# A change to a kernel

A Trainium2 kernel in raw Bass. Each change is traced through the code before it is run; then its result is given, and at the end why.

## The inputs

From the reference program:

~~~python
D_MODEL = 1024
BATCH = 1
SEQ = 512
DEPTH = 4
N_MIXERS = 3
D_FF = 4 * D_MODEL
Q_BLOCK = 128
ROPE_BASE = 10000.0
EPS = 1e-6
NEG_INF = -1e30
MLA_HEADS = 8
MLA_Q_RANK = 256
MLA_KV_RANK = 128
MLA_NOPE = 128
MLA_ROPE = 64
MLA_V = 128
SB_HEADS = 16
SB_HEAD_DIM = D_MODEL // SB_HEADS
RET_HEADS = 4
RET_KEY_DIM = D_MODEL // RET_HEADS
RET_VAL_DIM = 2 * D_MODEL // RET_HEADS
RET_CHUNK = 128
N_MLA_LAYERS = (DEPTH + 2) // 3
N_SB_LAYERS = (DEPTH + 1) // 3
N_RET_LAYERS = DEPTH // 3
DEPTH_2 = 1
HEAD_DIM = 64
ROPE_DIMS = HEAD_DIM // 4
ROPE_THETA = 500000.0
NORM_EPS = 1e-6
NEG_INF_2 = -1e30
NSA_HEADS = 8
NSA_KV_GROUPS = 2
NSA_Q_PER_KV = NSA_HEADS // NSA_KV_GROUPS
CMP_BLOCK = 32
CMP_STRIDE = 16
CMP_HIDDEN = 256
SLC_BLOCK = 64
SLC_TOPN = 16
FORCE_SCORE = 1e3
WIN = 512
NSA_QBLOCK = 64
DIL_PATTERNS = ((128, 1), (512, 4), (2048, 16))
DIL_GROUPS = len(DIL_PATTERNS)
DIL_HEADS_PER_GROUP = 4
DIL_WIDTH = DIL_HEADS_PER_GROUP * HEAD_DIM
DIL_BLOCK = 128
def setup_inputs(seed=0):
    out = dict(first_inputs(seed))
    for name, value in second_inputs(seed + 1).items():
        if name != "x":
            out[name + "_2"] = value
    return out
def setup_inputs(seed=0):
    import zlib
    import numpy as np
    out = dict(_drawn_inputs(seed))
    spreads = {}
    factors = {'mla_q_norm': 4.087,
     'ret_gn_g': 2.841,
     'norm1_g_2': 5.163,
     'nsa_q_norm_2': 8.0,
     'nsa_k_norm_2': 8.0,
     'cmp_pe_k_2': 8.0,
     'cmp_pe_v_2': 7.553,
     'dil_q_norm_2': 8.0,
     'dil_k_norm_2': 8.0,
     'norm2_g_2': 13.544}
    for name, (base, spread) in spreads.items():
        noise = np.random.default_rng([zlib.crc32(name.encode()), seed]).standard_normal(out[name].shape)
        drawn = base * np.exp(spread * noise) if base else spread * noise
        out[name] = __import__('jax').numpy.asarray(drawn.astype(out[name].dtype))
    for name, factor in factors.items():
        out[name] = (out[name] * factor).astype(out[name].dtype)
    return out
~~~

## The kernel

This version passes the check below. Parts that the changes do not touch are left out, as marked.

~~~python
from collections import Counter, namedtuple
from contextlib import ExitStack
import numpy as np
import concourse.bass as bass
from concourse import mybir
T = 512
D = 1024
P = 128
C = D // P
TB = T // P
FF = 4 * D
LAYERS = 4
# ... lines 13 to 21 left out
NSA_H, NSA_G, HD = 8, 2, 64
N_CMP = (T - 32) // 16 + 1
# ... lines 24 to 28 left out
BLOCK = 16
SPARSE = 128
# ... lines 31 to 53 left out
ARENA = 52
# ... lines 55 to 87 left out
def slots_of(stage):
    return {"mla": 4 + 1 + 1 + 3 + 8, "sb": 32, "ret": 64, "ffn": 64,
            "nsa": 20 + 4 + 8 + 1 + 4 + 1 + 16 + 6 + 8, "peer": 8 + 256}[stage[0]]
STICK = (((0, 3, 0), (0, 1, P)), ((1, 3, 0), (1, 1, P)), ((0, 2, 0), (1, 2, 2 * P)), ((0, 0, 0),), ((1, 0, 0),))
PAIR = len(STICK)
MERGE_ORDER = tuple(range(5, 16)) + tuple(range(5))
MERGE_EARLY = 10
# ... lines 95 to 100 stand in the diff
    ACT, ALU, AX = mybir.ActivationFunctionType, mybir.AluOpType, mybir.AxisListType
    n_slots = sum(slots_of(s) for s in stages)
    ctx = ExitStack()
    with ctx:
# ... lines 105 to 111 left out
        arena = rows[:, 0:ARENA, :]
        y = rows[:, ARENA:ARENA + C, :]
        rinv = rows[:, ARENA + C, :]
        tmp = rows[:, ARENA + C + 1, :]
# ... lines 116 to 126 left out
        gates = scalars[:, 11 * C:11 * C + TB * 24].rearrange("p (a n) -> p a n", a=TB)
        same = sb("same", [P, 8 * E2_PART], f16)
# ... lines 129 to 135 left out
        lat = sb("lat", [P, 6, TB])
        kv_root, q_root, kv_inv, q_inv, q_neg, row_bias = (lat[:, i, :] for i in range(6))
        ps = ctx.enter_context(nc.psum_tensor("ps", [P, 8, T], f32))
        ident, rot_mla, rot_nsa, window = (mat[:, i, :] for i in range(4))
# ... lines 140 to 145 left out
        arena16 = arena[:, :, :].bitcast(f16).rearrange("p c (a t) -> p c a t", a=2)
# ... lines 147 to 153 left out
        def v(name, i=0, n=1):
            return vec[:, VEC_AT[name] + i:VEC_AT[name] + i + n]
        def const(kind, name):
            at = PHASE_OFFSET.get(kind, 0)
            for k, w in PHASE_WIDTHS[kind].items():
                if k == name:
                    return pc[:, at:at + w]
                at += w
            raise KeyError(name)
# ... lines 163 to 223 left out
        s_score = sem("scores")
        s_masked = sem("masked")
        s_prob = sem("exponentials")
        s_normed = sem("probs")
        s_pt = sem("probs_transposed")
        s_ptc = sem("probs_copied")
        s_pv = sem("mixed_values")
        s_o = sem("head_out")
# ... lines 232 to 280 left out
        def mla_rows():
            rows = []
            for hd in range(MLA_H):
                half = slice(64 * (hd % 2), 64 * (hd % 2) + 64)
                for qb in range(TB):
                    q = slice(qb * P, qb * P + P)
                    n = (qb + 1) * P
                    products = [(arena[:, hd, q], arena[:, 12 + hd, 0:n]),
                                (arena[half, 8 + hd // 2, q], arena[half, 28, 0:n])]
                    values = [(P, arena[:, 20 + 2 * kb:22 + 2 * kb, :]
                               .rearrange("p a t -> p (a t)")[:, hd * P:hd * P + P]) for kb in range(qb + 1)]
                    mask = const("mla", "causal")[:, (TB - 1 - qb) * P:T]
                    rows.append(Row([Seg(products, n, mask, values)], None, None, hd, qb, True, True,
                                    arena16[:, hd] if qb == TB - 1 else None, 0, P))
            return rows
# ... lines 296 to 324 stand in the diff
                for qb in range(TB):
                    q = slice(qb * P, qb * P + P)
                    n = (qb + 1) * P
                    pair = []
                    for odd in range(2):
                        half = slice(64 * odd, 64 * odd + 64)
                        segs = []
# ... lines 332 to 340 left out
        cmp_k = arena[:, 48, 0:32]
        cmp_v = arena[:, 48, 64:192]
        cmp_h = arena[:, 48, 192:192 + 8 * 32].rearrange("p (a c) -> p a c", a=8)
        def nat(kb):
            return arena[:, 20 + 2 * kb:22 + 2 * kb, :].rearrange("p a t -> p (a t)")
# ... lines 346 to 390 left out
        def column(cols, k):
# ... lines 392 to 406 left out
                             [arena[:, 46, :], arena[:, 47, :], arena[:, 49, :]],
                             [arena[:, 50, :], arena[:, 51, :], arena[:, 6, :]]], 1, None)
        def probs(places, i):
            return places.probs[i % len(places.probs)]
# ... lines 411 to 417 stand in the diff
        def _(sp):
            def one(n, freed):
                if n >= RING:
                    sp.wait_ge(freed, n - RING + 1)
# ... lines 422 to 447 left out
            def late(c):
# ... lines 449 to 490 left out
        def _(pool):
            def weights_low(j, loops=0):
                pool.wait_ge(s_whigh, loops + (j + 1))
                nc.gpsimd.tensor_tensor(halves[:, j % RING, 1, :], ring[:, j % RING, :], halves[:, j % RING, 0, :],
                                        ALU.subtract).then_inc(s_wlow, 1)
# ... lines 496 to 511 left out
            for n, stage in enumerate(stages):
# ... lines 513 to 522 left out
                if stage[0] == "sb":
                    lows(done, end + 24 + AHEAD)
                    done = end + 24 + AHEAD
                    for n in range(SB_H // 2 * PAIR):
                        pool.wait_ge(s_logh, n + 1)
                        pair = stick_log16[:, PAIR * (n // PAIR % 2) + n % PAIR]
# ... lines 529 to 571 left out
        def _(pe):
# ... lines 573 to 601 left out
            def token_norms(place, inverse=mean_inv):
                seen["minv"] += 1
                pe.wait_ge(s_minv, seen["minv"])
                for tb in range(TB):
                    mm = nc.tensor.matmul(ps[:, place, tb * P:tb * P + P], inverse[:, tb:tb + 1].to_broadcast([P, P]),
                                          ident, start=True, stop=True)
# ... lines 608 to 688 left out
            def row_blocks(rows, places, late):
# ... lines 690 to 693 left out
                for i in range(len(rows) + lag + 2):
# ... lines 695 to 704 left out
                    if lag <= i < len(rows) + lag:
# ... lines 706 to 710 left out
                        for sg in r.segs:
# ... lines 712 to 714 left out
                            src = probs(places, i - lag)
# ... lines 716 to 721 left out
                    if i >= lag + 2:
# ... lines 723 to 729 left out
                        pt = turned(places, i - lag - 2)
                        todo = [(s, kb, nk, va) for s, sg in enumerate(r.segs) for kb, (nk, va) in enumerate(sg.values)]
# ... lines 732 to 824 left out
            def stick_breaking():
# ... lines 826 to 831 left out
                def logits(p, units, head=0):
# ... lines 833 to 836 left out
                    def score(u, c, kb, at):
                        half = slice(64 * c, 64 * c + 64)
# ... lines 839 to 861 left out
                def suffix(p, u):
                    pe.wait_ge(s_logl, PAIR * p + max(u, 2) + 1)
                    b = ps[:, (PAIR * p + u) % 6, :]
                    todo = [(suffix16, at, part) for c, kb, at in STICK[u] for part in logs(p, c, kb)]
# ... lines 866 to 871 left out
                def mixed(p):
                    pe.wait_ge(s_stick, PAIR * p + PAIR)
                    if p >= 2:
                        pe.wait_ge(s_o, p - 1 + seen["group"])
# ... lines 876 to 882 left out
                    mm.then_inc(s_pv, 1)
# ... lines 884 to 902 left out
                pe.wait_ge(s_o, seen["group"])
                linear([arena16[:, k] for k in range(C)], 8, after=output_norm)
            def retention():
                input_norm(h)
                for hd in range(RET_H):
# ... lines 908 to 911 left out
                    for kb in range(TB):
# ... lines 913 to 919 left out
                        mm.then_inc(s_score, 1)
# ... lines 921 to 924 left out
                    for m in range(4):
                        n = seen["rv"]
                        if n >= 2:
                            pe.wait_ge(s_o, seen["group"] - 1)
                        for kb in range(TB):
                            mm = nc.tensor.matmul(ps[:, 6 + n % 2, kb * P:T],
                                                  arena[:, 20 + kb, m * P:m * P + P],
                                                  arena[:, 28 + kb, 0:T - kb * P],
                                                  start=(kb == 0), stop=(kb == TB - 1), skip_group_check=True)
                        mm.then_inc(s_pv, 1)
                        seen["rv"] += 1
                        seen["group"] += 1
                    sum_squares([y[:, 4 + k, :] for k in range(4)])
                wait(s_gated, "gated", RET_H * 4)
                linear([arena16[:, k] for k in range(16)], 8, after=output_norm)
            def pair_rows(pairs, places, fill):
                lag, n = places.lag, len(pairs)
# ... lines 942 to 948 stand in the diff
                                if g >= 3:
                                    pe.wait_ge(s_masked, base_mask + g - 2)
                                a, b = sg.products[0]
                                nc.tensor.matmul(ps[:, g % 3, 0:sg.keys], a, b, start=True, stop=True)\
# ... lines 953 to 966 stand in the diff
                                src = probs(places, 2 * (i - lag) + c)
                                lo = T // 2 * c if shared else 0
                                for kb, (nk, _) in enumerate(row.segs[s].values):
                                    mm = nc.tensor.transpose(
                                        ps[0:nk, 3 + (g - base_pt) % 2, lo + kb * P:lo + kb * P + P],
                                        src[:, at + kb * P:at + kb * P + nk], ident)
                                if c or not shared:
                                    mm.then_inc(s_pt, 1)
                                    seen["pt"] += 1
                            at += pair[0].segs[s].keys
# ... lines 977 to 982 stand in the diff
                        seen["ptc"] += 1 if narrow(pair) else 2 * len(pair[0].segs)
                        pe.wait_ge(s_ptc, seen["ptc"])
                        todo = [(s, kb) for s, sg in enumerate(pair[0].segs) for kb in range(len(sg.values))]
                        for k, (s, kb) in enumerate(todo):
                            for c, row in enumerate(pair):
                                nk, va = row.segs[s].values[kb]
                                pt = turned(places, 2 * (i - lag - 1) + c)[s]
# ... lines 990 to 1000 stand in the diff
                first = seen["tile"]
                def stat(m):
                    if m in unit_rows:
                        u = unit_rows.index(m)
# ... lines 1005 to 1055 left out
                for kind in range(2):
                    for m in range(2):
                        linear(inputs, 1)
                        some_turns(1)
# ... lines 1060 to 1069 stand in the diff
                        some_turns(1)
                        linear(inputs, 1)
                linear(inputs, 1)
                w = ring[:, slot(), :]
                b = bank()
                pe.wait_ge(s_evac, compressed)
                for g in range(NSA_G):
                    for m in range(2):
                        mm = nc.tensor.matmul(b[64 * g:64 * g + 64, 0:N_CMP], w[:, 64 * m:64 * m + 64],
# ... lines 1079 to 1139 left out
            def experts():
# ... lines 1141 to 1149 left out
                for kind, m in head_order()[2:]:
                    if kind == "q":
                        linear([h16[:, k] for k in range(C)], m + 1, begun=m)
                    else:
                        pe.wait_ge(s_evac, t0 + head_tiles(("q", m)))
                        for c in range(2):
                            b = bank()
                            half = slice(64 * c, 64 * c + 64)
# ... lines 1158 to 1271 left out
        def _(act):
# ... lines 1273 to 1373 left out
            def row_blocks(rows, places):
                base_row, base_pv = seen["row"], seen["pv"]
                gi = 0
                lag = places.lag
                for i in range(len(rows) + lag + 3):
                    if i < len(rows):
                        r = rows[i]
                        keys = sum(sg.keys for sg in r.segs)
                        buf = probs(places, i)[:, 0:keys]
# ... lines 1383 to 1451 left out
            def ffn(with_ada):
# ... lines 1453 to 1455 left out
                with act.Fori(0, FF // P // 8) as i:
                    for j in range(8):
# ... lines 1458 to 1469 left out
                        nc.scalar.activation(hidden[:, bass.ds(i * 8 + j, 1), 0, :]
                                             .rearrange("p o t -> p (o t)"), relu, ACT.Copy).then_inc(s_hid, 1)
# ... lines 1472 to 1492 left out
            def stick_breaking():
# ... lines 1494 to 1500 left out
                def softplus(p, u):
                    n = PAIR * p + u
                    buf = stick_e[n % 4]
                    act.wait_ge(s_zc, n + 1)
                    nc.scalar.activation(buf, buf, ACT.Exp).then_inc(s_ac, 1)
                    seen["ac"] += 1
                    act.wait_ge(s_ac, seen["ac"])
                    nc.scalar.activation(buf, buf, ACT.Ln, bias=1.0).then_inc(s_sp, 1)
                def weights(p, u):
                    if u == 0 and p >= 2:
                        act.wait_ge(s_pv, seen["pv"] + p - 1)
# ... lines 1512 to 1514 left out
                for p in range(SB_H // 2 + 1):
# ... lines 1516 to 1525 left out
                    if p:
                        act.wait_ge(s_pv, seen["pv"] + p)
                        nc.scalar.activation(arena16[:, p - 1, 0], ps[:, 6 + (p - 1) % 2, :], ACT.Copy).then_inc(s_oh, 1)
# ... lines 1529 to 1533 left out
            def tokens_copy(dst, tb):
# ... lines 1535 to 1538 left out
                nc.scalar.activation(dst, ps[:, t % LIN_BANKS, :], ACT.Copy, scale=1.0 / W_SCALE).then_inc(s_evac, 1)
            def retention():
# ... lines 1541 to 1543 left out
                for hd in range(RET_H):
# ... lines 1545 to 1548 left out
                    if hd:
                        act.wait_ge(s_gated, 4 * hd)
                    for m in range(4):
                        weighted(arena[:, 24 + m, :], 1, func=ACT.Silu)
                    for m in range(4):
                        seen["pv"] += 1
                        act.wait_ge(s_pv, seen["pv"])
                        b = ps[:, 6 + m % 2, :]
                        square(y[:, 4 + m, :], b)
                        nc.scalar.activation(y[:, m, :], b, ACT.Copy).then_inc(s_o, 1)
                    rms(rinv, 2 * D // RET_H)
                seen["rot"] += 4 * RET_H
                output(2)
            def pair_rows(pairs, places, between):
                lag, n = places.lag, len(pairs)
# ... lines 1564 to 1570 stand in the diff
                            act.wait_ge(s_masked, seen["mask"] + 2 * len(row.segs) - 1 + c)
                            nc.scalar.activation(buf, buf, ACT.Exp, scale=-1.0, bias=small[:, at % 8:at % 8 + 1],
                                                 accum_out=small[:, 8 + at % 8:9 + at % 8]).then_inc(s_prob, 1)
                        seen["mask"] += 2 * len(pairs[i][0].segs)
                    if lag <= i < n + lag:
# ... lines 1576 to 1582 stand in the diff
                            nc.scalar.activation(
                                turned_pair(places, i - lag)[0:nk, :, 0:width],
# ... lines 1585 to 1591 stand in the diff
                                nk, width = row.segs[s].values[0][0], P * len(row.segs[s].values)
                                nc.scalar.activation(turned(places, 2 * (i - lag) + c)[s][0:nk, 0:width],
# ... lines 1594 to 1604 stand in the diff
                act.wait_ge(s_gains, 3)
                feed(seen["used"] + AHEAD)
                for m in range(20):
                    b = tile(1)
# ... lines 1609 to 1645 left out
                nc.scalar.activation(y[:, 7, 0:N_CMP], b[:, 0:N_CMP], ACT.Square, scale=1.0 / W_SCALE).then_inc(s_sq, 1)
# ... lines 1647 to 1682 left out
            def experts():
# ... lines 1684 to 1750 left out
                for f in range(FOLD):
                    half = slice(f * SPARSE, (f + 1) * SPARSE)
# ... lines 1753 to 1805 left out
        def _(dve):
            seen = Counter()
            def link(ins):
                seen["vd"] += 1
                ins.then_inc(s_vd, 1)
                dve.wait_ge(s_vd, seen["vd"])
# ... lines 1812 to 1814 left out
            def mul(out_, a, b):
                return nc.vector.tensor_tensor(out_, a, b, ALU.mult)
            def add(out_, a, b):
                return nc.vector.tensor_tensor(out_, a, b, ALU.add)
# ... lines 1819 to 2033 left out
            def angles(inv, parts=(0, 1)):
# ... lines 2035 to 2038 left out
                for i in parts:
# ... lines 2040 to 2044 left out
                    src = y[:, 0, :]
                    for part in TWO_PI:
                        link(nc.vector.scalar_tensor_tensor(out=r, in0=k, scalar=-part, in1=src, op0=ALU.mult,
                                                            op1=ALU.add))
                        src = r
# ... lines 2050 to 2056 left out
            def row_blocks(rows, places, between):
                base_row, base_pt = seen["row"], seen["pt"]
                done_pt = []
                gi = 0
                lag = places.lag
                for i in range(len(rows) + lag + 4):
                    if i < len(rows):
# ... lines 2064 to 2068 left out
                        buf = probs(places, i)
# ... lines 2070 to 2086 left out
                    if 1 <= i < len(rows) + 1:
                        r = rows[i - 1]
                        keys = sum(sg.keys for sg in r.segs)
                        buf = probs(places, i - 1)[:, 0:keys]
                        total = small[:, 4 + (i - 1) % 4:5 + (i - 1) % 4]
                        inv = small[:, 8 + (i - 1) % 4:9 + (i - 1) % 4]
# ... lines 2093 to 2100 left out
            def mla():
                first = seen["mla"] == 0
                for k, name in enumerate(("q_norm", "q_norm", "kv_norm")):
                    own = latent_gains[k]
# ... lines 2105 to 2153 left out
            def ffn(with_ada):
# ... lines 2155 to 2171 left out
                if with_ada:
                    for n in range(ADA_PIECES):
# ... lines 2174 to 2176 left out
                        nc.vector.tensor_tensor(ada_low[:, piece], ada_sum[:, piece], ada_high[:, piece],
                                                ALU.subtract).then_inc(s_adal, 1)
# ... lines 2179 to 2191 left out
            def ada_groups(m):
                for g in (2 * m - 2, 2 * m - 1):
                    seen["adag"] += 1
                    dve.wait_ge(s_adag, seen["adag"])
                    own = tmp.rearrange("p (a n) -> p a n", n=P)
                    diagonal = ident.rearrange("p (a n) -> p a n", a=1).to_broadcast([P, TB, P])
                    mul(own, ps[:, 6 + g % 2, :].rearrange("p (a n) -> p a n", n=P), diagonal).then_inc(s_adax, 1)
                    dve.wait_ge(s_adax, seen["adag"])
                    link(nc.vector.tensor_reduce(out=mod[:, TB * g:TB * g + TB], in_=own, axis=AX.X, op=ALU.add))
            def stick_breaking():
# ... lines 2202 to 2205 left out
                for dst, src in ((suffix16, const("sb", "suffix")), (minus16, const("sb", "minus_ones")),
                                 (fill16, const("sb", "fill_future")), (ident16, ident)):
                    nc.vector.tensor_copy(dst, src).then_inc(s_sbc, 1)
# ... lines 2209 to 2223 left out
                for p in range(SB_H // 2 + 1):
# ... lines 2225 to 2234 left out
                    if p:
                        dve.wait_ge(s_oh, seen["group"] + 1)
                        nc.vector.tensor_tensor(arena16[:, p - 1, 1], ps[:, 6 + (p - 1) % 2, :], arena16[:, p - 1, 0],
                                                ALU.subtract).then_inc(s_o, 1)
                        seen["group"] += 1
                output(1)
            def retention():
# ... lines 2242 to 2248 left out
                for hd in range(RET_H):
                    tiles(4)
                    for a in (16, 18):
                        first, second = arena[:, a, :], arena[:, a + 1, :]
                        mul(y[:, 4, :], first, cos).then_inc(s_vd, 1)
                        mul(y[:, 5, :], second, sin).then_inc(s_vd, 1)
                        mul(y[:, 6, :], second, cos).then_inc(s_vd, 1)
                        seen["vd"] += 3
                        link(mul(y[:, 7, :], first, sin))
                        nc.vector.tensor_tensor(first, y[:, 4, :], y[:, 5, :], ALU.subtract).then_inc(s_rot, 1)
# ... lines 2259 to 2262 left out
                    for kb in range(TB):
                        w = T - kb * P
                        n = seen["seg"]
                        dve.wait_ge(s_score, n + 1)
                        mul(arena[:, 28 + kb, 0:w], ps[:, 4 + kb % 2, 0:w], decay[:, 0:w]).then_inc(s_dec, 1)
                        seen["seg"] += 1
                    tiles(4 + 4 + 1)
                    inverse(rinv)
                    for m in range(4):
                        link(scaled(y[:, m, :], y[:, m, :], v("gn_g", 4 * hd + m), rinv[:, :]))
                        link(mul(y[:, m, :], y[:, m, :], arena[:, 24 + m, :]))
                        halve(arena16[:, 4 * hd + m], y[:, m, :], s_vd, s_gated)
                output(1)
            def pair_rows(pairs, places):
# ... lines 2277 to 2288 stand in the diff
                                sg, rw = row.segs[s], 2 * i + c
                                seen["seg"] += 1
                                dve.wait_ge(s_score, seen["seg"])
                                low = small[:, rw % 8:rw % 8 + 1]
                                if s:
                                    dve.wait_ge(s_masked, seen["mask"] - 1)
                                nc.vector.tensor_tensor_reduce(
                                    out=probs(places, rw)[:, at:at + sg.keys],
                                    in0=ps[:, (seen["seg"] - 1 - base_seg) % 3, 0:sg.keys], in1=sg.mask, scale=-1.0,
                                    scalar=3.0e38 if s == 0 else low, op0=ALU.add, op1=ALU.min, accum_out=low)\
                                    .then_inc(s_masked, 1)
                                seen["mask"] += 1
                                if c or not narrow(pairs[i]):
# ... lines 2302 to 2326 stand in the diff
                nc.vector.tensor_scalar(every, every, 1.0 / W_SCALE, None, ALU.mult).then_inc(s_gains, 1)
                dve.wait_ge(s_gains, 1)
                for name in ("nsa_q", "dil_q"):
                    gain_ = v(name, 0, VEC_WIDTHS[name])
                    nc.vector.tensor_scalar(gain_, gain_, HD ** -0.5, None, ALU.mult).then_inc(s_gains, 1)
                split_input("norm1")
                heads = ident[0:STATS, 0:STATS].rearrange("p (a o) -> p a o", o=1).to_broadcast([STATS, STATS, HD])
                nc.vector.tensor_copy(spreads[:, 0:STATS * HD].rearrange("p (a o) -> p a o", o=HD), heads)\
                    .then_inc(s_gains, 1)
                dve.wait_ge(s_phase, seen["phase"])
                tiles(8)
                for kind, name in enumerate(("pe_k", "pe_v")):
# ... lines 2339 to 2345 stand in the diff
                cos, sin = const("nsa", "cos"), const("nsa", "sin")
                def inverse_norms(n):
                    seen["statr"] += 1
                    dve.wait_ge(s_statr, seen["statr"])
                    nc.vector.reciprocal(y[0:STATS, 5, 0:n], y[0:STATS, 4, 0:n]).then_inc(s_rr, 1)
                def roped(u, chunk, cos_, sin_, n):
                    seen["spread"] += 1
                    dve.wait_ge(s_spread, seen["spread"])
                    link(mul(y[:, 6, 0:n], ps[:, 4 + u % 2, 0:n], sin_))
                    link(mul(chunk, chunk, cos_))
                    link(add(chunk, chunk, y[:, 6, 0:n]))
                    mul(chunk, chunk, ps[:, 6 + u % 2, 0:n]).then_inc(s_rope, 1)
                inverse_norms(T)
                for u in range(UNITS):
                    roped(u, arena[:, unit_rows[u], :], cos, sin, T)
                dve.wait_ge(s_rope, UNITS)
# ... lines 2362 to 2367 stand in the diff
                dve.wait_ge(s_used, base + 54)
                assert seen["tile"] == marks["up_tile"] and base + 54 == marks["up_used"]
                unit, ended, used = 0, marks["up_tl"], base + 54
                for m in range(8):
                    dve.wait_ge(s_sig, 2 * m + 2)
                    for depth, dst, weight in ((4, y[:, m, :], arena[:, 28 + m, :]),
# ... lines 2374 to 2378 left out
                        nc.vector.scalar_tensor_tensor(out=dst, in0=ps[:, seen["tile"] % LIN_BANKS, :],
                                                       scalar=1.0 / W_SCALE, in1=weight, op0=ALU.mult,
                                                       op1=ALU.mult).then_inc(s_evac, 1)
# ... lines 2382 to 2384 left out
                for m in range(C):
                    dve.wait_ge(s_used, base + 60 + m + 1)
                    nc.vector.scalar_tensor_tensor(out=x[:, m, :], in0=ps[:, 4 + m % 4, :], scalar=1.0 / W_SCALE,
                                                   in1=x[:, m, :], op0=ALU.mult, op1=ALU.add).then_inc(s_x, 1)
# ... lines 2389 to 2399 left out
            def experts():
# ... lines 2401 to 2409 left out
                for hd in range(PEER_H):
                    at = hd % 4
                    dve.wait_ge(s_evac, t0 + head_tiles(("s", hd)))
                    choose(lambda i: top_v[:, at, i // 2, i % 2, :], lambda i: top_i[:, at, i // 2, i % 2, :],
                           lambda i: key_scores[:, hd, i % 2, i // 2, :], 2 * TB)
                    for low, high, width, lo in ((0, 4, PEER_K, 0), (4, PEER_K, 3, 4 * PEER_K)):
                        shape = [P, TB, high - low, width]
                        step = PEER_K if low == 0 else 4
                        pairs = cand[:, :, lo:lo + (high - low) * step].rearrange("p b (i j) -> p b i j", j=step)
# ... lines 2419 to 2473 left out
                sums, inverse_ = gate_sums, gate_scales
# ... lines 2475 to 2492 left out
                pairs = [P, 8, P // 2, 2]
# ... lines 2494 to 2499 left out
                def doubled(j, part):
                    at = SPARSE + BLOCK * j
                    src = chosen[:, :, at:at + BLOCK].rearrange("p c (t o) -> p c t o", o=1)
                    nc.vector.tensor_copy(twice_[:, j % 2], src.to_broadcast([P, 4, BLOCK, 2])).then_inc(s_twice, 1)
                def one_hots(batch, part):
# ... lines 2505 to 2507 left out
                    buf = j % 2
# ... lines 2509 to 2531 left out
                def low(j, part):
# ... lines 2533 to 2535 left out
                    pair = acts16[:, lo:lo + E2_PART, :, j, :]
# ... lines 2537 to 2598 left out
                for s in range(E2_PART):
# ... lines 2600 to 2603 left out
                    if s == LAST_STEPS + 1:
                        dve.wait_ge(s_folded, 1)
                        sums = ps[:, 6:6 + C * SPARSE // T, :].rearrange("p b (c t) -> p (b c) t", t=SPARSE)
# ... lines 2607 to 2667 left out
    kind, layer = stage
# ... lines 2669 to 2685 left out
        for hd in range(RET_H):
# ... lines 2687 to 2699 left out
        pair = 0
# ... lines 2701 to 2709 left out
        both = np.concatenate([up, a["w_up_dil_2"]], 0)
# ... lines 2711 to 2718 left out
    inv = lambda n, dim: (np.float32(10000.0) ** (-np.arange(0, dim, 2, dtype=np.float32) / np.float32(dim)))
# ... lines 2720 to 2755 left out
        inv = np.float32(500000.0) ** (-(np.arange(8, dtype=np.float32) * 2.0 / 16)).astype(np.float32)
# ... lines 2757 to 2784 left out
    for kind in PHASE_WIDTHS:
# ... lines 2786 to 2802 left out
~~~

## The check

Each version is built for the chip and then run in the instruction-level simulator with its race detector on. The run must end, and the outputs must be finite and agree with the reference within bounds. A version can fail by a data race, a semaphore race, a deadlock, NaN or inf, wrong values, a read of memory that it has not written, or a refusal by the build. The simulator fills memory that was never written with NaN and refuses most reads of bytes that still belong to an earlier tile.

## Change 1, to the kernel above

~~~diff
--- before.py
+++ after.py
@@ -95,6 +95,7 @@
 MERGE_LATE = 16 - MERGE_EARLY
 MERGE_BANK = 7
 Seg = namedtuple("Seg", "products keys mask values")
+Compressed = namedtuple("Compressed", "group")
 Row = namedtuple("Row", "segs gate ok group qb start stop dest out_lo out_n")
 def build(nc, wstream, u_rows, v_rows, ada, ada_first, vecs, mats, phase, x_in, positions, out, stages):
     f32, f16, i32, u32 = mybir.dt.float32, mybir.dt.float16, mybir.dt.int32, mybir.dt.uint32
@@ -296,29 +297,30 @@
         def nsa_pairs():
             pairs = []
             for j in range(4):
+                pairs.append(Compressed(j))
                 for qb in range(TB):
                     q = slice(qb * P, qb * P + P)
                     n = (qb + 1) * P
-                    for br in range(3):
+                    for br in (1, 2):
                         pair = []
                         for g in range(NSA_G):
                             hd = 4 * g + j
                             half = slice(64 * g, 64 * g + 64)
-                            if br == 0:
-                                seg = Seg([(arena[half, j, q], cmp_k[half, 0:N_CMP])], N_CMP,
-                                          const("nsa", "cmp_mask")[:, 32 * qb:32 * qb + N_CMP],
-                                          [(N_CMP, cmp_v[0:N_CMP, 64 * g:64 * g + 64])])
-                            else:
-                                at = 128 * (br - 1) + 64 * g
-                                seg = Seg([(arena[half, j, q], arena[half, 3 + br, 0:n])], n,
-                                          const("nsa", "causal")[:, (TB - 1 - qb) * P:T],
-                                          [(P, nat(kb)[:, at:at + 64]) for kb in range(qb + 1)])
-                            ok = v("row_ok") if br == 0 and qb == 0 else None
-                            pair.append(Row([seg], gates[:, qb, 3 * hd + br:3 * hd + br + 1], ok, j, qb,
-                                            br == 0, br == 2, arena16[:, j] if qb == TB - 1 and br == 2 else None,
+                            at = 128 * (br - 1) + 64 * g
+                            seg = Seg([(arena[half, j, q], arena[half, 3 + br, 0:n])], n,
+                                      const("nsa", "causal")[:, (TB - 1 - qb) * P:T],
+                                      [(P, nat(kb)[:, at:at + 64]) for kb in range(qb + 1)])
+                            pair.append(Row([seg], gates[:, qb, 3 * hd + br:3 * hd + br + 1], None, j, qb,
+                                            False, br == 2, arena16[:, j] if qb == TB - 1 and br == 2 else None,
                                             64 * g, 64))
                         pairs.append(pair)
             return pairs
+        def compressed(buf):
+            return buf[:, 0:8 * 32].rearrange("p (a n) -> p a n", a=8)[:, :, 0:N_CMP]
+        def is_compressed(pair):
+            return isinstance(pair, Compressed)
+        def rows_before(pairs, i):
+            return sum(1 if is_compressed(pair) else 2 for pair in pairs[:i])
         def dil_pairs():
             pairs = []
             for c in range(2):
@@ -411,7 +413,7 @@
         def turned(places, i):
             return places.turned[i % len(places.turned)]
         def narrow(pair):
-            return len(pair[0].segs) == 1 and len(pair[0].segs[0].values) <= 2
+            return not is_compressed(pair) and len(pair[0].segs) == 1 and len(pair[0].segs[0].values) <= 2
         def turned_pair(places, i):
             return places.pairs[i % len(places.pairs)]
         @block.sync
@@ -942,7 +944,20 @@
                 base_seg, base_pt, base_row, base_mask = seen["seg"], seen["pt"], seen["row"], seen["mask"]
                 base_group, base_ptc = seen["group"], seen["ptc"]
                 for i in range(n + lag + 1):
-                    if i < n:
+                    if i < n and is_compressed(pairs[i]):
+                        g = seen["seg"] - base_seg
+                        if g >= 3:
+                            pe.wait_ge(s_masked, base_mask + g - 2)
+                        for c in range(NSA_G):
+                            half = slice(64 * c, 64 * c + 64)
+                            for qb in range(TB):
+                                at = 32 * (TB * c + qb)
+                                mm = nc.tensor.matmul(ps[:, g % 3, at:at + N_CMP],
+                                                      arena[half, pairs[i].group, qb * P:qb * P + P],
+                                                      cmp_k[half, 0:N_CMP], start=True, stop=True)
+                        mm.then_inc(s_score, 1)
+                        seen["seg"] += 1
+                    elif i < n:
                         for s in range(len(pairs[i][0].segs)):
                             for row in pairs[i]:
                                 sg, g = row.segs[s], seen["seg"] - base_seg
@@ -953,14 +968,26 @@
                                     .then_inc(s_score, 1)
                                 seen["seg"] += 1
                     fill(i, 0)
-                    if lag <= i < n + lag:
+                    if lag <= i < n + lag and is_compressed(pairs[i - lag]):
+                        pe.wait_ge(s_normed, base_row + rows_before(pairs, i - lag) + 1)
+                        for c in range(NSA_G):
+                            g = seen["pt"]
+                            if g - base_pt >= 2:
+                                pe.wait_ge(s_ptc, base_ptc + g - base_pt - 1)
+                            for qb in range(TB):
+                                at = 32 * (TB * c + qb)
+                                mm = nc.tensor.transpose(ps[0:N_CMP, 3 + (g - base_pt) % 2, qb * P:qb * P + P],
+                                                         probs(places, 2 * (i - lag))[:, at:at + N_CMP], ident)
+                            mm.then_inc(s_pt, 1)
+                            seen["pt"] += 1
+                    elif lag <= i < n + lag:
                         pair = pairs[i - lag]
                         at = 0
                         for s in range(len(pair[0].segs)):
                             for c, row in enumerate(pair):
                                 g = seen["pt"]
                                 if s == 0:
-                                    pe.wait_ge(s_normed, base_row + 2 * (i - lag) + c + 1)
+                                    pe.wait_ge(s_normed, base_row + rows_before(pairs, i - lag) + c + 1)
                                 shared = narrow(pair)
                                 if g - base_pt >= 2 and not (shared and c):
                                     pe.wait_ge(s_ptc, base_ptc + g - base_pt - 1)
@@ -977,6 +1004,18 @@
                     fill(i, 1)
                     if i >= lag + 1:
                         pair = pairs[i - lag - 1]
+                        if is_compressed(pair):
+                            if pair.group >= 2:
+                                pe.wait_ge(s_o, base_group + pair.group - 1)
+                            seen["ptc"] += 2
+                            pe.wait_ge(s_ptc, seen["ptc"])
+                            for c in range(NSA_G):
+                                mm = nc.tensor.matmul(ps[64 * c:64 * c + 64, 5 + pair.group % 2, :],
+                                                      cmp_v[0:N_CMP, 64 * c:64 * c + 64],
+                                                      turned(places, 2 * (i - lag - 1) + c)[0][0:N_CMP, :],
+                                                      start=True, stop=False, skip_group_check=True)
+                            mm.then_inc(s_pv, 1)
+                            continue
                         group = pair[0].group
                         if pair[0].qb == 0 and pair[0].start and group >= 2:
                             pe.wait_ge(s_o, base_group + group - 1 - pairs[0][0].group)
@@ -990,11 +1029,11 @@
                                 mm = nc.tensor.matmul(
                                     ps[row.out_lo:row.out_lo + 64, 5 + group % 2, row.qb * P:row.qb * P + P], va,
                                     pt[0:nk, kb * P:kb * P + P], start=(row.start and k == 0),
-                                    stop=(row.stop and k == len(todo) - 1))
+                                    stop=(row.stop and k == len(todo) - 1), skip_group_check=True)
                         mm.then_inc(s_pv, 1)
-                seen["row"] += 2 * n
+                seen["row"] += rows_before(pairs, n)
                 seen["mask"] += seen["seg"] - base_seg
-                seen["group"] += len({p[0].group for p in pairs})
+                seen["group"] += len({p[0].group for p in pairs if not is_compressed(p)})
                 pe.wait_ge(s_o, seen["group"])
             def nsa():
                 input_norm(h)
@@ -1060,10 +1099,10 @@
                         b = bank()
                         for late in range(2):
                             w = slot()
-                            src = arena16[:, 44 + 2 * kind + late].rearrange("p a (g c s) -> p a g c s", g=NSA_G, s=8)
+                            src = arena16[:, 44 + 2 * kind + late].rearrange("p a (s g c) -> p a s g c", g=NSA_G, s=8)
                             for t in range(8):
                                 mm = split_tile(b[:, 0:2 * N_CMP].rearrange("p (g c) -> p g c", g=NSA_G), w,
-                                                slice(t * P, t * P + P), src[:, :, :, late:late + N_CMP, t],
+                                                slice(t * P, t * P + P), src[:, :, t, :, late:late + N_CMP],
                                                 late + t == 0, late == 1 and t == 7)
                             mm.then_inc(s_used, 1)
                         compressed = seen["tile"]
@@ -1564,7 +1603,12 @@
                 base_row, base_pv, base_pt = seen["row"], seen["pv"], seen["pt"]
                 for i in range(n + lag + 2):
                     between(i)
-                    if i < n:
+                    if i < n and is_compressed(pairs[i]):
+                        buf = compressed(probs(places, 2 * i))
+                        seen["mask"] += 1
+                        act.wait_ge(s_masked, seen["mask"])
+                        nc.scalar.activation(buf, buf, ACT.Exp).then_inc(s_prob, 1)
+                    elif i < n:
                         for c, row in enumerate(pairs[i]):
                             at = 2 * i + c
                             buf = probs(places, at)[:, 0:sum(sg.keys for sg in row.segs)]
@@ -1576,7 +1620,14 @@
                         pair = pairs[i - lag]
                         if 2 * (i - lag) >= len(places.turned):
                             act.wait_ge(s_pv, base_pv + i - lag - len(places.turned) // 2 + 1)
-                        if narrow(pair):
+                        if is_compressed(pair):
+                            for c in range(NSA_G):
+                                g = seen["pt"]
+                                act.wait_ge(s_pt, g + 1)
+                                nc.scalar.activation(turned(places, 2 * (i - lag) + c)[0][0:N_CMP, :],
+                                                     ps[0:N_CMP, 3 + (g - base_pt) % 2, :], ACT.Copy).then_inc(s_ptc, 1)
+                                seen["pt"] += 1
+                        elif narrow(pair):
                             g = seen["pt"]
                             act.wait_ge(s_pt, g + 1)
                             nk, width = pair[0].segs[0].values[0][0], P * len(pair[0].segs[0].values)
@@ -1585,7 +1636,7 @@
                                 ps[0:nk, 3 + (g - base_pt) % 2, :].rearrange("p (c n) -> p c n", c=2)[:, :, 0:width],
                                 ACT.Copy).then_inc(s_ptc, 1)
                             seen["pt"] += 1
-                        for s in range(0 if narrow(pair) else len(pair[0].segs)):
+                        for s in range(0 if is_compressed(pair) or narrow(pair) else len(pair[0].segs)):
                             for c, row in enumerate(pair):
                                 g = seen["pt"]
                                 act.wait_ge(s_pt, g + 1)
@@ -1594,11 +1645,12 @@
                                                      ps[0:nk, 3 + (g - base_pt) % 2, 0:width], ACT.Copy)\
                                     .then_inc(s_ptc, 1)
                                 seen["pt"] += 1
-                    if i >= lag + 2 and pairs[i - lag - 2][0].dest is not None:
+                    if i >= lag + 2 and not is_compressed(pairs[i - lag - 2]) \
+                            and pairs[i - lag - 2][0].dest is not None:
                         row = pairs[i - lag - 2][0]
                         act.wait_ge(s_pv, base_pv + i - lag - 1)
                         nc.scalar.activation(row.dest[:, 0], ps[:, 5 + row.group % 2, :], ACT.Copy).then_inc(s_oh, 1)
-                seen["row"] += 2 * n
+                seen["row"] += rows_before(pairs, n)
                 seen["pv"] += n
             def nsa():
                 split_input(None)
@@ -2277,12 +2329,30 @@
                 lag, n = places.lag, len(pairs)
                 base_row, base_pt, base_seg = seen["row"], seen["pt"], seen["seg"]
                 done_pt = []
+                largest, sums, scales = [lat[:, 2 * k:2 * k + 2, :].rearrange("p a n -> p (a n)") for k in range(3)]
+                def each_row_of(column):
+                    return column.rearrange("p (a o) -> p a o", o=1).to_broadcast([P, 8, N_CMP])
                 for i in range(n + lag + 3):
                     if i < n:
-                        nsegs = len(pairs[i][0].segs)
                         for c in range(2):
                             if 2 * i + c >= len(places.probs):
                                 dve.wait_ge(s_pt, done_pt[2 * i + c - len(places.probs)])
+                    if i < n and is_compressed(pairs[i]):
+                        buf = compressed(probs(places, 2 * i))
+                        mask = const("nsa", "cmp_mask").rearrange("p (o a n) -> p o a n", o=1, a=TB)[:, :, :, 0:N_CMP]
+                        score = ps[:, (seen["seg"] - base_seg) % 3, 0:8 * 32]
+                        seen["seg"] += 1
+                        seen["mask"] += 1
+                        seen["pt"] += 2
+                        done_pt += [seen["pt"], seen["pt"]]
+                        dve.wait_ge(s_score, seen["seg"])
+                        link(add(buf.rearrange("p (c a) n -> p c a n", c=2),
+                                 score.rearrange("p (c a n) -> p c a n", c=2, a=TB)[:, :, :, 0:N_CMP],
+                                 mask.to_broadcast([P, 2, TB, N_CMP])))
+                        link(nc.vector.tensor_reduce(out=largest, in_=buf, axis=AX.X, op=ALU.max))
+                        nc.vector.tensor_tensor(buf, buf, each_row_of(largest), ALU.subtract).then_inc(s_masked, 1)
+                    elif i < n:
+                        nsegs = len(pairs[i][0].segs)
                         at = 0
                         for s in range(nsegs):
                             for c, row in enumerate(pairs[i]):
@@ -2302,25 +2372,33 @@
                                     seen["pt"] += 1
                             at += pairs[i][0].segs[s].keys
                         done_pt += [seen["pt"] - int(not narrow(pairs[i])), seen["pt"]]
-                    if i >= lag + 3 and pairs[i - lag - 3][0].dest is not None:
+                    if i >= lag + 3 and not is_compressed(pairs[i - lag - 3]) \
+                            and pairs[i - lag - 3][0].dest is not None:
                         row = pairs[i - lag - 3][0]
                         dve.wait_ge(s_oh, seen["group"] + 1)
                         nc.vector.tensor_tensor(row.dest[:, 1], ps[:, 5 + row.group % 2, :], row.dest[:, 0],
                                                 ALU.subtract).then_inc(s_o, 1)
                         seen["group"] += 1
-                    if 1 <= i < n + 1:
+                    if 1 <= i < n + 1 and is_compressed(pairs[i - 1]):
+                        buf = compressed(probs(places, 2 * (i - 1)))
+                        dve.wait_ge(s_prob, base_row + rows_before(pairs, i))
+                        link(nc.vector.tensor_reduce(out=sums, in_=buf, axis=AX.X, op=ALU.add))
+                        link(nc.vector.reciprocal(scales, sums))
+                        own = gates.rearrange("p a (c n) -> p c a n", c=2)[:, :, :, 3 * pairs[i - 1].group]
+                        by_head = scales.rearrange("p (c a) -> p c a", c=2)
+                        link(mul(by_head, by_head, own))
+                        mul(buf, buf, each_row_of(scales)).then_inc(s_normed, 1)
+                    elif 1 <= i < n + 1:
                         at = 2 * (i - 1) % 8
-                        dve.wait_ge(s_prob, base_row + 2 * i)
+                        dve.wait_ge(s_prob, base_row + rows_before(pairs, i))
                         link(nc.vector.reciprocal(small[:, 16 + at:18 + at], small[:, 8 + at:10 + at]))
                         for c, row in enumerate(pairs[i - 1]):
                             rw = 2 * (i - 1) + c
                             buf = probs(places, rw)[:, 0:sum(sg.keys for sg in row.segs)]
                             inv = small[:, 16 + rw % 8:17 + rw % 8]
-                            if row.ok is not None:
-                                link(mul(inv, inv, row.ok))
                             nc.vector.tensor_scalar(buf, buf, inv, 1.0 if row.gate is None else row.gate,
                                                     ALU.mult, ALU.mult).then_inc(s_normed, 1)
-                seen["row"] += 2 * n
+                seen["row"] += rows_before(pairs, n)
             def nsa():
                 base = seen["used"]
                 every = v("nsa_q", 0, 10)
@@ -2339,7 +2417,7 @@
                     raw = arena[:, 6 + kind, :].rearrange("p (c s) -> p c s", s=8)
                     for late in range(2):
                         pos = v(name, 8 * late, 8).rearrange("p (o s) -> p o s", o=1).to_broadcast([P, T // 8, 8])
-                        link(add(tmp.rearrange("p (c s) -> p c s", s=8), raw, pos))
+                        link(add(tmp.rearrange("p (s c) -> p c s", s=8), raw, pos))
                         halve(arena16[:, 44 + 2 * kind + late], tmp, s_vd, s_pe)
                         seen["pe"] += 1
                         dve.wait_ge(s_pe, seen["pe"])
@@ -2362,6 +2440,8 @@
                 inverse_norms(N_CMP)
                 roped(UNITS, cmp_k[:, 0:N_CMP], cos[:, 31:T:16], sin[:, 31:T:16], N_CMP)
                 tiles(12 + 4 + 4 + 2 + 4 + 1 + MERGE_EARLY)
+                first_gates = gates[:, 0, 0:24:3]
+                link(nc.vector.tensor_scalar(first_gates, first_gates, v("row_ok"), None, ALU.mult))
                 pair_rows(nsa_pairs(), nsa_places)
                 pair_rows(dil_pairs(), dil_places)
                 tiles(MERGE_LATE)
~~~

### Trace

Step 1. Hunks in order.
- `Compressed(group)` is a new one-field tuple.
- `nsa_pairs` yields one `Compressed(j)` then 8 pairs (qb 0..3, br 1,2) per group: 36 entries where there were 48. The rows have `start=False`, `ok=None`. New helpers are `compressed`, `is_compressed`, `rows_before`.
- `narrow` guards against `Compressed`.
- PE: 8 score matmuls go into one bank `g % 3`; 4 transposes per c go into bank `3 + ...`; two 512-column value matmuls go into bank `5 + group % 2`; totals change.
- PE: the `src` view of rows 44..47 becomes `(s g c)`.
- ACT: one Exp, two copies to `turned`, guarded loops.
- DVE: `lat` is reused for `largest, sums, scales`; masking and normalising are batched; the `row.ok` line goes.
- DVE: `tmp` is written as `(s c)`.
- DVE: `first_gates` is multiplied by `row_ok`.

Step 2. Could the tuple break an index? `pairs[0][0].group` on a `Compressed` would ask an int for `.group`. It stands inside `if pair[0].qb == 0 and pair[0].start and group >= 2`. NSA rows have `start` False, so the argument is not evaluated; in dil, `pairs[0]` is a list of Rows. The `dest` tests on ACT and DVE have `not is_compressed(...)` first. The PE `continue` follows `fill(i, 1)` and ends a body whose remaining lines are the ordinary value matmuls.

Step 3. Scores and masks. A compressed entry adds 1 to `seg` on PE and DVE, 1 to `mask` on DVE and ACT; PE's closing `seen["mask"] += seen["seg"] - base_seg` agrees. First trips: entry 0 is g=0, entry 1 is g=1,2, entry 2 is g=3,4. At g=3 (bank 0) PE waits `base_mask + 1`. That increment is on the subtraction, after the linked `add` has read bank 0. Middle: entry 9 is g=17, bank 2, waiting for 15 masks, so g=14 has been read. Last: entry 35 is g=66,67. Each count has a matching increment.

Step 4. Rows. `rows_before(1)=1`, `rows_before(2)=3`, `rows_before(9)=17`, total 68. ACT gives `s_prob` once for entry 0 and twice for entry 1. DVE at i=1 waits `base_row + 1`, at i=2 `base_row + 3`. PE waits `s_normed` at `base_row + 0 + 1` for entry 0, then `base_row + 1 + c + 1`, which are 2 and 3. All three add 68 at the end.

Step 5. Transposes. PE gives two `s_pt` per compressed entry; ACT takes two, DVE adds 2 and appends two `done_pt` entries, keeping index `2*i + c` valid. Bank reuse: the third transpose group g=2 waits `base_ptc + 1`. At value time `seen["ptc"] += 2` equals ACT's two copies. Columns read are `at..at+30` of each 32, and `compressed` writes exactly those 31. All 512 columns of partitions 0..30 in the PSUM bank are written before ACT copies them. `turned` is already used at width `P * 4` for qb=3, so 512 fits.

Step 6. Values. Two start=True matmuls cover columns 0..511 on partitions 0..63 and 64..127, which are different quadrants, so neither clears the other's bits. Later rows run with start False, so they add to set bits, and no later start touches that bank within the group. The Trainium skill's PSUM page says first_mm clears a whole bank on the written quadrants; one start per quadrant satisfies it. For group 2 (entry 18) PE waits `s_o` at `base_group + 1`, which DVE gives after entry 8, at i = 8 + lag + 3, earlier than PE's i = 18 + lag + 1. Group 3 waits for 2. No cycle appears.

Step 7. Score bank and row tiles. c=0 contracts partitions 0..63 and c=1 partitions 64..127, and both now write bank `g % 3` on all quadrants; formerly each had its own bank. The PSUM page warns that writes from different row tiles into one bank and quadrant may collide. The matmuls at c=0,qb=3 and c=1,qb=0 are back to back, with no wait between. Does the check see it? STICK unit 2, `((0, 2, 0), (1, 2, 2 * P))`, apparently puts both halves into one bank in the version that passes, though the matmul itself is left out. The addresses are disjoint and both writes are on one queue. This is a hazard on silicon and stays open as a small risk for this check.

Step 8. Numerics of the batch. Old: the negated masked score, its min, then Exp with scale -1 and bias. New: score + mask, max, subtract, Exp: the same value. `link` orders add, reduce and subtract on DVE; a wait on `s_masked` orders Exp. A wholly masked row gives differences of 0 and sum 31, so it is finite. The gate index `3 * group` inside the c-half of 12 is 12c + 3j, equal to `3 * hd` with hd = 4c + j. `scales` order (c a) matches `at = 32 * (TB * c + qb)`.

Step 9. Operands. The add has free dims 2, 4, 31, the mask with step 0 on the first: three dims. The tensor_tensor layout is three 3-D patterns, and the partition count is carried separately, so this fits. One PSUM input only. The reductions give [P, 8]. `lat` views are 2 × 4 = 8 columns each; the printed names of `lat` belong to MLA values, and NSA is a later stage, so the bytes are dead unless a left-out line says otherwise.

Step 10. Compressed input layout. DVE writes column c*8+s at s*64+c, c in 0..63; PE reads s*64 + g*32 + c, formerly g*256 + c*8 + s. With c64 = 32g + c these are the same column. Late slices 0:31 and 1:32 stay in range.

Step 11. `first_gates = gates[:, 0, 0:24:3]` names the br=0 gates of block 0 for all 8 heads, matching the removed `ok` condition. It is linked before `pair_rows`. The read of `gates` moves ahead of the `s_prob` wait. The gate writer is left out; the `tiles(... + MERGE_EARLY)` wait covers the projection tiles and ten merge tiles, which suggests it comes after the gates, but the line is not shown.

Step 12. `fill` and `between` get 36 entries rather than 48; their bodies are left out. Early merges are awaited before `pair_rows` and `MERGE_LATE` after dil, so nothing printed depends on 48.

Step 13. Weighing. No printed count disagrees, and layouts and formulas agree. The open risks are the shared score bank (B), the gate read (B) and the left-out fills (D). The riskiest new access is the batched bank `g % 3`, closed for reuse by `pe.wait_ge(s_masked, base_mask + g - 2)`. The forecast is that the version passes.

Verdict before the run: it passes the check (chance of passing: 80 in 100).

### Result

The version failed with a data race.

~~~text
PsumBankConflict: PSUM bank conflict (core 0): PE WRITE(ps) and the earlier PE WRITE(ps) both use PSUM bank 0, partitions 0-31, and nothing orders them: the earlier instruction is PE instruction #11959 and engine PE is only synchronized with PE instructions through #11955. PSUM collision: two Tensor Engine matmuls from different row tiles (stationary operands at SBUF partitions 0 and 64, tiling mode 64x128) write the same PSUM bank quadrant (partitions 0-127 and 0-127) without ordering. The PE array runs different row tiles of one tiling mode concurrently; on trn2 this is NRT error 1004 (PSUM_COLLISION) at 4 or more fp32 columns per matmul and silently wrong sums at 1-2 columns.
Prior Instruction I-15168 :  PE Matmult out=[dt.float32@ps_set+96:[[4096, 128], [1, 31]]] in=[dt.float32@rows_set+24576:[[35328, 64], [1, 31]], dt.float32@rows_set+384:[[35328, 64], [1, 128]]] start_tensor_calc=True stop_tensor_calc=True tile_size=(64, 128) tile_position=(0, 0) 
Current Instruction I-15169 :  PE Matmult out=[dt.float32@ps_set+128:[[4096, 128], [1, 31]]] in=[dt.float32@rows_set+2285568:[[35328, 64], [1, 31]], dt.float32@rows_set+2260992:[[35328, 64], [1, 128]]] start_tensor_calc=True stop_tensor_calc=True tile_size=(64, 128) tile_position=(64, 0) 
~~~

## Trying a fix

Step 7 found this: I-15168 is c=0, qb=3 (row tile 0, column 96) and I-15169 is c=1, qb=0 (row tile 64, column 128), both in bank 0, unordered. The repair restores one `g % 3` bank per half, with matching counts; no other printed place repeats it.

~~~diff
--- before.py
+++ after.py
@@ -946,16 +946,16 @@
                 for i in range(n + lag + 1):
                     if i < n and is_compressed(pairs[i]):
-                        g = seen["seg"] - base_seg
-                        if g >= 3:
-                            pe.wait_ge(s_masked, base_mask + g - 2)
                         for c in range(NSA_G):
+                            g = seen["seg"] - base_seg
+                            if g >= 3:
+                                pe.wait_ge(s_masked, base_mask + g - 2)
                             half = slice(64 * c, 64 * c + 64)
                             for qb in range(TB):
-                                at = 32 * (TB * c + qb)
+                                at = 32 * qb
                                 mm = nc.tensor.matmul(ps[:, g % 3, at:at + N_CMP],
                                                       arena[half, pairs[i].group, qb * P:qb * P + P],
                                                       cmp_k[half, 0:N_CMP], start=True, stop=True)
-                        mm.then_inc(s_score, 1)
-                        seen["seg"] += 1
+                            mm.then_inc(s_score, 1)
+                            seen["seg"] += 1
                     elif i < n:
                         for s in range(len(pairs[i][0].segs)):
@@ -1606,5 +1606,5 @@
                     if i < n and is_compressed(pairs[i]):
                         buf = compressed(probs(places, 2 * i))
-                        seen["mask"] += 1
+                        seen["mask"] += 2
                         act.wait_ge(s_masked, seen["mask"])
                         nc.scalar.activation(buf, buf, ACT.Exp).then_inc(s_prob, 1)
@@ -2340,16 +2340,20 @@
                     if i < n and is_compressed(pairs[i]):
                         buf = compressed(probs(places, 2 * i))
-                        mask = const("nsa", "cmp_mask").rearrange("p (o a n) -> p o a n", o=1, a=TB)[:, :, :, 0:N_CMP]
-                        score = ps[:, (seen["seg"] - base_seg) % 3, 0:8 * 32]
-                        seen["seg"] += 1
-                        seen["mask"] += 1
+                        mask = const("nsa", "cmp_mask").rearrange("p (a n) -> p a n", a=TB)[:, :, 0:N_CMP]
+                        seen["mask"] += 2
                         seen["pt"] += 2
                         done_pt += [seen["pt"], seen["pt"]]
-                        dve.wait_ge(s_score, seen["seg"])
-                        link(add(buf.rearrange("p (c a) n -> p c a n", c=2),
-                                 score.rearrange("p (c a n) -> p c a n", c=2, a=TB)[:, :, :, 0:N_CMP],
-                                 mask.to_broadcast([P, 2, TB, N_CMP])))
+                        for c in range(NSA_G):
+                            score = ps[:, (seen["seg"] - base_seg) % 3, 0:TB * 32]
+                            seen["seg"] += 1
+                            dve.wait_ge(s_score, seen["seg"])
+                            link(add(buf[:, TB * c:TB * c + TB, :],
+                                     score.rearrange("p (a n) -> p a n", a=TB)[:, :, 0:N_CMP], mask))
                         link(nc.vector.tensor_reduce(out=largest, in_=buf, axis=AX.X, op=ALU.max))
-                        nc.vector.tensor_tensor(buf, buf, each_row_of(largest), ALU.subtract).then_inc(s_masked, 1)
+                        for c in range(NSA_G):
+                            part = buf[:, TB * c:TB * c + TB, :]
+                            top = largest[:, TB * c:TB * c + TB].rearrange("p (a o) -> p a o", o=1)
+                            nc.vector.tensor_tensor(part, part, top.to_broadcast([P, TB, N_CMP]), ALU.subtract)\
+                                .then_inc(s_masked, 1)
                     elif i < n:
                         nsegs = len(pairs[i][0].segs)
~~~

Adjacent halves now use different banks, and reuse of a bank waits for a subtraction that follows both linked adds. Every entry counts two scores and two masks on PE, DVE and ACT, 72 in all, so the bank cadence matches the kernel before the change. Row counts stay at 68. The remaining risk is a second fault hidden behind the early stop, in the batched gates, the value matmuls or the left-out fills; none shows in the printed code. Chance of passing: 82 in 100.

The patched version passed the check.

The pass confirms one bank per half, with two scores and two masks per entry. It does not show that the subtraction had to be split, and the patched version was not run on a chip. The text of the try says that scores and masks are both counted on PE, DVE and ACT; ACT counts only the masks. The patch cures the fault by separate banks. The `pe.wait_ge(s_masked, base_mask + g - 2)` that now stands between the halves from g = 3 on waits for an earlier reader of the second half's bank and does not order one half after the other. It gives up the shared score bank, the single masking add and the single subtraction; the batched Exp and normalising stay. The printed code shows no other place to mend.

## Why change 1 failed

Different row tiles of one tiling mode may not write one PSUM bank and quadrant at the same time, and software must order them; disjoint columns do not help. The rule is in the message and on the Trainium skill's PSUM page. Before the change `seen["seg"]` advanced per row, so the halves had separate banks. A chip would be harmed: each matmul writes 31 fp32 columns, past the 4 from which error 1004 is given.

The trace in hindsight. Step 7 had the exact pair and then let it go. "The addresses are disjoint and both writes are on one queue" is no defence: the PSUM page guards by bank and quadrant, and starting and completing in program order does not stop row tiles from overlapping. The precedent from `STICK` rested on "apparently", with its matmul not printed. The real precedent was printed: ordinary rows advance `seen["seg"]` per row, so their halves land in different banks of `ps[:, g % 3, 0:sg.keys]`.

Step 13 then closed the batched bank by `pe.wait_ge(s_masked, base_mask + g - 2)`. That line orders reuse between values of g; it says nothing about two writers that share one g. The hazard in hand should have made the forecast a failure.

The counts recounted in steps 3, 4 and 6 hold for the version traced. The other risks named, the gate read and the fills, are unchanged in the patched version, which passed the check.

To carry over. When matmuls are batched into one PSUM bank, compare the start partitions of their operands: different row tiles (here 0 and 64) of one tiling mode (here 64x128) writing the same bank and quadrants need a wait or an explicit drain, or separate banks or quadrants, even with disjoint columns on one queue.
